# A change to a kernel

A Trainium2 kernel in Tile. Each change is traced through the code before it is run; then its result is given, and at the end why.

## The inputs

From the reference program:

~~~python
D_MODEL = 1024
BATCH = 1
SEQ = 1024
DEPTH = 1
CHUNK = 64
N_META = 16
DN_HEADS = 8
DN_DK = 128
DN_DV = 256
DN_CONV = 4
DN_QK = DN_HEADS * DN_DK
DN_V = DN_HEADS * DN_DV
SB_HEADS = 8
SB_DH = 128
SB_W = SB_HEADS * SB_DH
SB_BLOCK = 128
D_FF = -(-8 * D_MODEL // (3 * 256)) * 256
PROJ_WIDTH = 2 * DN_QK + 2 * DN_V + 2 * DN_HEADS + 3 * SB_W + 2 * D_MODEL
RMS_EPS = 1e-6
L2_EPS = 1e-6
kernel_name = 'hybrid_gdn_stickbreak_block'
_drawn_inputs = setup_inputs
def setup_inputs(seed: int = 0) -> dict:
    key = jax.random.key(seed)
    ks = jax.random.split(key, 20)
    f32 = jnp.float32
    def nrm(k, shape, fan_in):
        return jax.random.normal(k, shape, f32) * (fan_in ** -0.5)
    def gain(k, n):
        return 1.0 + 0.02 * jax.random.normal(k, (DEPTH, n), f32)
    dt = jnp.exp(jax.random.uniform(ks[7], (DEPTH, DN_HEADS), f32) * (math.log(0.1) - math.log(1e-3)) + math.log(1e-3))
    return {
        'x': jax.random.normal(ks[0], (BATCH, SEQ, D_MODEL), f32),
        'meta_tokens': jax.random.normal(ks[1], (N_META, D_MODEL), f32),
        'norm_mix_gain': gain(ks[2], D_MODEL),
        'w_in': nrm(ks[3], (DEPTH, D_MODEL, PROJ_WIDTH), D_MODEL),
        'conv_q': nrm(ks[4], (DEPTH, DN_CONV, DN_QK), DN_CONV),
        'conv_k': nrm(ks[5], (DEPTH, DN_CONV, DN_QK), DN_CONV),
        'conv_v': nrm(ks[6], (DEPTH, DN_CONV, DN_V), DN_CONV),
        'dn_a_log': jnp.log(jax.random.uniform(ks[8], (DEPTH, DN_HEADS), f32, 1.0, 16.0)),
        'dn_dt_bias': dt + jnp.log(-jnp.expm1(-dt)),
        'dn_out_norm_gain': gain(ks[9], DN_DV),
        'sb_q_norm_gain': gain(ks[10], SB_DH),
        'sb_k_norm_gain': gain(ks[11], SB_DH),
        'w_branch_dn': nrm(ks[12], (DEPTH, DN_V, D_MODEL), DN_V),
        'w_branch_sb': nrm(ks[13], (DEPTH, SB_W, D_MODEL), SB_W),
        'w_out': nrm(ks[14], (DEPTH, D_MODEL, D_MODEL), D_MODEL),
        'norm_ffn_gain': gain(ks[15], D_MODEL),
        'w_ffn_in': nrm(ks[16], (DEPTH, D_MODEL, 2 * D_FF), D_MODEL),
        'w_ffn_out': nrm(ks[17], (DEPTH, D_FF, D_MODEL), D_FF),
    }
def setup_inputs(seed=0):
    import zlib
    import numpy as np
    out = dict(_drawn_inputs(seed))
    spreads = {}
    factors = {'norm_mix_gain': 3.92,
     'dn_out_norm_gain': 8.0,
     'sb_q_norm_gain': 24.999,
     'sb_k_norm_gain': 25.452,
     'norm_ffn_gain': 12.824}
    for name, (base, spread) in spreads.items():
        noise = np.random.default_rng([zlib.crc32(name.encode()), seed]).standard_normal(out[name].shape)
        drawn = base * np.exp(spread * noise) if base else spread * noise
        out[name] = __import__('jax').numpy.asarray(drawn.astype(out[name].dtype))
    for name, factor in factors.items():
        out[name] = (out[name] * factor).astype(out[name].dtype)
    return out
~~~

## The kernel

This version passes the check below. Parts that the changes do not touch are left out, as marked.

~~~python
from contextlib import ExitStack
import numpy as np
import concourse.bass as bass
import concourse.tile as tile
from concourse import mybir
from concourse.masks import make_identity
F32 = mybir.dt.float32
R32 = mybir.dt.float32r
AF = mybir.ActivationFunctionType
ALU = mybir.AluOpType
AX = mybir.AxisListType
P = 128
D = 1024
KT = D // P
S = 1024
NM = 16
T = S + NM
NC = S // P
H = 8
DFF = 2816
NF = DFF // P
EPS = 1e-6
NK0 = 2
HSC = float(128 ** -0.5)
CONV_CHUNKS = ((0, 348), (344, 350), (690, 350))
FULL_CHUNKS = ((0, 348), (348, 346), (694, 346))
REAL_CHUNKS = ((NM, 512), (NM + 512, 512))
START_CHUNKS = ((0, 264), (260, 392), (648, 392))
PIECES = ((0, 272), (272, 384), (656, 384))
def bc(ap, shape):
    return ap.broadcast_to(shape)
def build(tc, ctx, hT, w_mix, w_ab, w_bd, w_bs, w_o, w_fi, w_fo, small, adt, outT):
    nc = tc.nc
    PS = bass.MemoryType.PSUM
    DR = bass.MemoryType.DRAM
    cp = ctx.enter_context(tc.tile_pool(name="cp", bufs=1))
    wp = ctx.enter_context(tc.tile_pool(name="wp", bufs=2))
    slab = ctx.enter_context(tc.tile_pool(name="slab", bufs=16))
    dram = ctx.enter_context(tc.tile_pool(name="dram", bufs=1, space=DR))
    dramr = ctx.enter_context(tc.tile_pool(name="dramr", bufs=3, space=DR))
    ps_st = ExitStack()
    psp = ps_st.enter_context(tc.tile_pool(name="psp", bufs=3, space=PS))
    def pool(name, bufs, side=None):
        st = ExitStack()
        return st.enter_context(tc.tile_pool(name=name, bufs=bufs, side=side, reuse_waits="tile")), st
    def pj():
        return psp.tile([P, 512], F32, tag="pj", name="pj", bufs=3)
    def ptr():
        return psp.tile([P, 512], F32, tag="ptr", name="ptr", bufs=2)
    def pch():
        return psp.tile([P, 512], F32, tag="pch", name="pch", bufs=2)
    def pout():
        return psp.tile([P, 512], F32, tag="pout", name="pout", bufs=1)
    ident = cp.tile([P, P], F32, name="ident")
    make_identity(nc, ident)
    ones = cp.tile([P, P], F32, name="ones")
    nc.gpsimd.memset(ones, 1.0)
    nhalf = cp.tile([P, 32], F32, name="nhalf")
    nc.gpsimd.memset(nhalf, -0.5)
    def pow_nhalf(out, in_):
        n = in_.shape[-1]
        nc.gpsimd.tensor_tensor(out, in_, nhalf[: in_.shape[0], :n], op=ALU.pow)
    sm = cp.tile([P, 148], F32, name="sm")
# ... lines 64 to 70 left out
    ad = cp.tile([P, 16], F32, name="ad")
    nc.sync.dma_start(ad, adt.partition_broadcast(P))
    def load_w(src, eng=None):
        wr = wp.tile([P, KT, P], F32, name="wr")
        nc.sync.dma_start(wr, src.rearrange("p (k c) -> p k c", c=P))
        wh = wp.tile([P, KT, P], R32, name="wh")
        wl = wp.tile([P, KT, P], R32, name="wl")
        nc.scalar.copy(wh, wr)
        (eng or nc.vector).tensor_tensor(wl, wr, wh.bitcast(F32), op=ALU.subtract)
        return wh, wl
    def mm3(ps, pairs):
        n = 3 * len(pairs)
        i = 0
        for (ah, al, bh, bl) in pairs:
            for (u, v) in ((ah, bh), (ah, bl), (al, bh)):
                nc.tensor.matmul(ps, u, v, start=(i == 0), stop=(i == n - 1))
                i += 1
    def projs(tiles, src, chunks):
        xh, xl = src
        for ci, (s, n) in enumerate(chunks):
            for (wh, wl), evac, m in tiles:
                ps = pj()
                mm3(ps[:m, :n], [(wh[:, k, :m], wl[:, k, :m], xh[k][:, s:s + n], xl[k][:, s:s + n])
                                 for k in range(KT)])
                evac(ci, ps[:m, :n], s, n)
    def proj(w, src, chunks, evac):
        projs([(w, evac, P)], src, chunks)
    rows_d = dram.tile([2, 9, H, P], F32, name="rows_d")
    odn_d = dram.tile([2 * H, P, S], F32, name="odn_d")
    osb_d = dram.tile([H, P, S], F32, name="osb_d")
    zs_d = dram.tile([2 * H, P, S], F32, name="zs_d")
    kt_d = dram.tile([H, P, T], F32, name="kt_d")
    kd_d = dram.tile([H, P, NC, P], F32, name="kd_d")
    tt_d = dram.tile([H, P, S], F32, name="tt_d")
    da_d = dram.tile([H, P, S], F32, name="da_d")
    h2_d = dram.tile([KT, P, S], F32, name="h2_d")
    act_d = dram.tile([NF, P, S], F32, name="act_d")
    gate_d = dram.tile([2 * KT, P, S], F32, name="gate_d")
    xh = [slab.tile([P, T], R32, tag="s", name=f"xh{k}") for k in range(KT)]
    xl = [slab.tile([P, T], R32, tag="s", name=f"xl{k}") for k in range(KT)]
# ... lines 111 to 113 left out
    p0 = p0ctx.enter_context(tc.tile_pool(name="p0", bufs=1))
    for pi, (s, n) in enumerate(PIECES):
        hx = p0.tile([P, KT, n], F32, name=f"hx{pi}")
# ... lines 117 to 119 left out
        if pi == 0:
            war = cp.tile([P, KT, 16], F32, name="war")
            nc.sync.dma_start(war, w_ab.rearrange("p (k c) -> p k c", c=16))
            wah = cp.tile([P, KT, 16], R32, name="wah")
            nc.scalar.copy(wah, war)
            wal = cp.tile([P, KT, 16], R32, name="wal")
            nc.vector.tensor_tensor(wal, war, wah.bitcast(F32), op=ALU.subtract)
            wk0 = [load_w(w_mix[8 + h], nc.gpsimd) for h in range(NK0)]
    POOLK = (2, 5)
    def sums(pi):
# ... lines 130 to 137 left out
        sq = p0.tile([P, KT, 384], F32, name="sq")
# ... lines 139 to 145 left out
        rs = p0.tile([1, 384], F32, name="rs")
# ... lines 147 to 151 left out
        rr = p0.tile([P, 4], F32, name="rr", bufs=2)
# ... lines 153 to 165 left out
    def norm(pi, prow):
# ... lines 167 to 170 left out
        row = p0.tile([P, 384], F32, name="row")
# ... lines 172 to 187 left out
    gp, gp_st = pool("gp", 2)
    sml, sml_st = pool("sml", 1)
    beta = sml.tile([P, 9, H], F32, name="beta")
    nbe = sml.tile([P, 9, H], F32, name="nbe")
    egl = sml.tile([P, 9, H], F32, name="egl")
    rka = sml.tile([P, 9, H], F32, name="rka")
    sea = sml.tile([P, 9, H], F32, name="sea")
    ttm = sml.tile([NM, H, NM], F32, name="ttm")
    dtm = sml.tile([NM, H, NM], F32, name="dtm")
    dnc, dnc_st = pool("dnc", 1)
    p1, p1_st = pool("p1", 1)
    pk, pk_st = pool("pk", 2, "right")
    bias = pk.tile([P, 9, H, 2], F32, name="bias", bufs=1)
    ekd = pk.tile([P, 9, H], F32, name="ekd", bufs=1)
    def chain(*gens):
        for g in gens:
            yield from g
    def merge(*gens):
        gens = list(gens)
        while gens:
            for g in list(gens):
                if next(g, merge) is merge:
                    gens.remove(g)
    blk = dnc.tile([P, 8], F32, name="blk")
    nc.gpsimd.affine_select(out=blk, in_=ones[:, :8], pattern=[[-16, 8]], compare_op=ALU.is_ge,
                            fill=0.0, base=0, channel_multiplier=1)
    nc.gpsimd.affine_select(out=blk, in_=blk, pattern=[[16, 8]], compare_op=ALU.is_ge,
                            fill=0.0, base=15, channel_multiplier=-1)
    id16 = dnc.tile([P, 16], F32, name="id16")
    nc.vector.tensor_reduce(out=id16, in_=ident.rearrange("p (b i) -> p i b", i=16), axis=AX.X, op=ALU.add)
    blk2 = dnc.tile([P, 2], F32, name="blk2")
    nc.vector.tensor_reduce(out=blk2, in_=blk.rearrange("p (k two) -> p two k", two=2), axis=AX.X, op=ALU.add)
    m16 = dnc.tile([P, 32], F32, name="m16")
# ... lines 221 to 223 left out
    def gates(n):
        for _ in range(n):
            j = next(gi)
            spill_tile(72 + j, gate_d[j], False)
            yield
    def spill_tile(m, dst, silu):
        w = load_w(w_mix[m])
        def ev(ci, ps, s, n):
            gt = gp.tile([P, 512], F32, name="gt")
            nc.scalar.activation(gt, ps, AF.Sigmoid)
            if silu:
                nc.vector.tensor_tensor(gt, gt, ps, op=ALU.mult)
            nc.sync.dma_start(dst[:, ci * 512:(ci + 1) * 512], gt)
        proj(w, xn, REAL_CHUNKS, ev)
    def conv_evac(y, m):
        def ev(ci, ps, s, n):
            o = s if ci == 0 else s + 4
            e = s + n
            nc.scalar.activation(y[:, o:e], ps[:, o - s:n], AF.Copy, scale=cw[:, m, 3:4])
            for j in (2, 1, 0):
                sh = 3 - j
                oo = max(o, sh)
                nc.vector.scalar_tensor_tensor(y[:, oo:e], ps[:, oo - s - sh:n - sh], cw[:, m, j:j + 1],
                                               y[:, oo:e], op0=ALU.mult, op1=ALU.add)
            sg = gp.tile([P, 512], F32, tag="gt", name="sg")
            nc.scalar.activation(sg[:, :e - o], y[:, o:e], AF.Sigmoid)
            nc.vector.tensor_tensor(y[:, o:e], y[:, o:e], sg[:, :e - o], op=ALU.mult)
        return ev
    def conv_tile(y, m):
        proj(load_w(w_mix[m]), xn, CONV_CHUNKS, conv_evac(y, m))
    def tokview(t):
        return t.rearrange("p (n t) -> p n t", t=P)
    full = p1.tile([P, P], F32, name="full")
    nc.gpsimd.affine_select(out=full, in_=ones, pattern=[[1, P]], compare_op=ALU.is_ge,
                            fill=0.0, base=0, channel_multiplier=-1)
    suf = p1.tile([P, P], F32, name="suf")
    nc.gpsimd.affine_select(out=suf, in_=ones, pattern=[[-1, P]], compare_op=ALU.is_gt,
                            fill=0.0, base=0, channel_multiplier=1)
    loc = p1.tile([P, P], F32, name="loc")
    nc.gpsimd.tensor_copy(loc, full)
    nc.gpsimd.memset(loc[0:64, 64:128], 0.0)
    b2m = p1.tile([P, P], F32, name="b2m")
    nc.gpsimd.memset(b2m, 0.0)
    nc.gpsimd.tensor_copy(b2m[0:64, 0:64], suf[0:64, 0:64])
    nc.gpsimd.tensor_scalar(out=b2m[64:128, 64:128], in0=full[64:128, 64:128], scalar1=-1.0, scalar2=None,
                            op0=ALU.mult)
    abT = p1.tile([16, T], F32, name="abT")
    def ev_ab(ci, ps, s, n):
        nc.scalar.copy(abT[:, s:s + n], ps)
    yk0 = [pk.tile([P, T], F32, name="yk", bufs=3) for h in range(NK0)]
    projs([((wah, wal), ev_ab, 16)] + [(wk0[h], conv_evac(yk0[h], 8 + h), P) for h in range(NK0)],
          xn, START_CHUNKS)
    pab = ptr()
    for n in range(NC):
        nc.tensor.transpose(pab[:, n * 16:(n + 1) * 16], abT[:, NM + n * P:NM + (n + 1) * P], ident[:16, :16])
    nc.tensor.transpose(pab[:16, 128:144], abT[:, 0:NM], ident[:16, :16])
    ab = p1.tile([P, 9, 16], F32, name="ab")
    nc.vector.memset(ab, 0.0)
    nc.vector.tensor_copy(ab[:, 0:8, :], pab[:, 0:128].rearrange("p (n c) -> p n c", c=16))
    nc.vector.tensor_copy(ab[:16, 8, :], pab[:16, 128:144])
    sh = (P, 9, H)
    a = p1.tile([P, 9, H], F32, name="a")
    nc.vector.tensor_tensor(a, ab[:, :, 0:8], bc(ad[:, 8:16].unsqueeze(1), sh), op=ALU.add)
    nab = p1.tile([P, 9, H], F32, name="nab")
    nc.vector.scalar_tensor_tensor(nab, a, -1.0, a, op0=ALU.mult, op1=ALU.min)
    e = p1.tile([P, 9, H], F32, name="e")
    nc.scalar.activation(e, nab, AF.Exp)
    u = p1.tile([P, 9, H], F32, name="u")
    nc.vector.tensor_scalar(out=u, in0=e, scalar1=2.0, scalar2=None, op0=ALU.add)
    nc.vector.reciprocal(u, u)
    nc.vector.tensor_tensor(u, u, e, op=ALU.mult)
    u2 = p1.tile([P, 9, H], F32, name="u2")
    nc.vector.tensor_tensor(u2, u, u, op=ALU.mult)
    lnu = p1.tile([P, 9, H], F32, name="lnu")
    nc.vector.tensor_scalar(out=lnu, in0=u2, scalar1=1.0 / 19, scalar2=None, op0=ALU.mult)
    for c in (17, 15, 13, 11, 9, 7, 5, 3):
        nc.vector.scalar_tensor_tensor(lnu, lnu, 1.0 / c, u2, op0=ALU.add, op1=ALU.mult)
    nc.vector.scalar_tensor_tensor(lnu, lnu, 1.0, u, op0=ALU.add, op1=ALU.mult)
    nc.vector.tensor_scalar(out=lnu, in0=lnu, scalar1=2.0, scalar2=None, op0=ALU.mult)
    nc.vector.scalar_tensor_tensor(lnu, a, 0.0, lnu, op0=ALU.max, op1=ALU.add)
    na = p1.tile([P, 8], F32, name="na")
    nc.scalar.activation(na, ad[:, 0:8], AF.Exp)
    nc.vector.tensor_scalar(out=na, in0=na, scalar1=-1.0, scalar2=None, op0=ALU.mult)
    g = p1.tile([P, 9, H], F32, name="g")
    nc.vector.memset(g, 0.0)
    nc.vector.tensor_tensor(g[:, 0:8, :], lnu[:, 0:8, :], bc(na.unsqueeze(1), (P, 8, H)), op=ALU.mult)
    nc.vector.tensor_tensor(g[:16, 8, :], lnu[:16, 8, :], na[:16], op=ALU.mult)
    nc.scalar.activation(beta, ab[:, :, 8:16], AF.Sigmoid)
    gf = g.rearrange("p n h -> p (n h)")
    pg = ptr()
    for j, m in enumerate((loc, b2m, full, suf, ones)):
        nc.tensor.matmul(pg[:, j * 72:(j + 1) * 72], m, gf, start=True, stop=True)
    def pgv(j):
        return pg[:, j * 72:(j + 1) * 72].rearrange("p (n h) -> p n h", h=H)
    gl = p1.tile([P, 72], F32, name="gl")
    nc.vector.tensor_copy(gl, pg[:, 0:72])
    nc.vector.tensor_scalar(out=bias[:, :, :, 0], in0=pgv(0), scalar1=-1.0, scalar2=None, op0=ALU.mult)
    nc.vector.tensor_copy(bias[:, :, :, 1], pgv(1))
    eg = p1.tile([P, 9, H], F32, name="eg")
    nc.scalar.activation(eg, pgv(2), AF.Exp)
    nc.scalar.activation(ekd, pgv(3), AF.Exp)
# ... lines 325 to 329 left out
    rws = p1.tile([72, 2, P], F32, name="rws")
    nc.scalar.copy(rws, prw[:72, 0:256].rearrange("p (a b) -> p a b", b=P))
    nc.sync.dma_start(rows_d.rearrange("a n h t -> (n h) a t"), rws)
    growm = p1.tile([NM, H, NM], F32, name="growm")
    nc.sync.dma_start(growm, rows_d[0, 8, :, 0:NM].partition_broadcast(NM))
    nc.vector.tensor_tensor(growm, growm, bc(bias[:16, 8, :, 0].unsqueeze(2), (NM, H, NM)), op=ALU.add)
    nc.gpsimd.affine_select(out=growm, in_=growm, pattern=[[0, H], [1, NM]], compare_op=ALU.is_ge,
                            fill=-1e30, base=0, channel_multiplier=-1)
    nc.scalar.activation(dtm, growm, AF.Exp)
    p1_st.close()
# ... lines 340 to 342 left out
    def keys_rows(h):
        gr = pk.tile([P, NC, P], F32, name="gr")
        nc.sync.dma_start(gr, rows_d[0, 0:NC, h, :].partition_broadcast(P))
        kst[h] = {"gr": gr}
    def keys_bias(h):
        gr = kst[h]["gr"]
        g4 = gr.rearrange("p n (a b) -> p n a b", a=2)
        nc.vector.tensor_tensor(g4, g4, bc(bias[:, 0:NC, h, :].unsqueeze(3), (P, NC, 2, 64)), op=ALU.add)
        nc.gpsimd.affine_select(out=gr, in_=gr, pattern=[[0, NC], [1, P]], compare_op=ALU.is_ge,
                                fill=-1e30, base=0, channel_multiplier=-1)
    def keys_exp(h):
        gr = kst[h]["gr"]
        nc.scalar.activation(gr, gr, AF.Exp)
    def keys_tr(h):
        yk = ykt[h]
        kT = pk.tile([P, NC, P], F32, name="kT")
        so = pk.tile([P, 9], F32, name="so")
        nc.gpsimd.memset(so[:, 8:9], 0.0)
        sq = pk.tile([P, P], F32, name="sqx", bufs=1)
# ... lines 362 to 375 left out
    def keys_norm(h):
        so = kst[h]["so"]
        rk = rka[:, :, h]
        nc.gpsimd.tensor_scalar(out=rk, in0=so, scalar1=EPS, scalar2=None, op0=ALU.add)
        nc.gpsimd.tensor_tensor(rk, rk, nhalf[:, :9], op=ALU.pow)
        sr_ = pk.tile([P, 9], F32, name="rk")
        nc.gpsimd.tensor_tensor(sr_, rk, beta[:, :, h], op=ALU.mult)
        nc.gpsimd.tensor_tensor(sea[:, :, h], rk, ekd[:, :, h], op=ALU.mult)
        nc.gpsimd.tensor_tensor(nbe[:, :, h], nbe[:, :, h], rk, op=ALU.mult)
        kst[h]["s"] = sr_
    def keys_kk(h):
        yk = ykt[h]
        ks = [yk[:, NM + n * P:NM + (n + 1) * P] for n in range(NC)]
        pkk = [pch() for q in range(2)]
        for q in range(2):
            for j in range(4):
                nc.tensor.matmul(pkk[q][:, j * P:(j + 1) * P], ks[4 * q + j], ks[4 * q + j], start=True, stop=True)
        pm = pout()
        nc.tensor.matmul(pm[:16, 0:16], yk[:, 0:NM], yk[:, 0:NM], start=True, stop=True)
        kst[h].update(pkk=pkk, pm=pm)
    def keys_row(h):
        prk = ptr()
        nc.tensor.transpose(prk[:9, :P], kst[h]["s"], ident)
        rkr = pk.tile([9, P], F32, name="rkr")
        nc.scalar.copy(rkr, prk[:9, :P])
        rkd = dramr.tile([T], F32, name="rkd")
        nc.sync.dma_start(rkd[0:NM].unsqueeze(0), rkr[8:9, 0:NM])
        nc.sync.dma_start(rkd[NM:T].rearrange("(n t) -> n t", t=P), rkr[0:8, :])
        kst[h]["rkd"] = rkd
    def keys_lt(h):
        k = kst[h]
        gr = k["gr"]
        nc.vector.tensor_tensor(gr, gr, bc(rka[:, 0:NC, h].unsqueeze(2), (P, NC, P)), op=ALU.mult)
        lt = ap_.tile([P, NC, P], F32, name="lt", bufs=3)
# ... lines 410 to 412 left out
        cmpd = pk.tile([P, 9, 16], F32, name="cmpd")
# ... lines 414 to 417 left out
    def keys_rowx(h):
        k = kst[h]
        nc.sync.dma_start(da_d[h], k["gr"].rearrange("p n t -> p (n t)"))
        rowx = pk.tile([P, T], F32, name="rowx", bufs=1)
        nc.sync.dma_start(rowx, k["rkd"].partition_broadcast(P))
        k["rowx"] = rowx
    def keys_kd(h):
        kT = kst[h]["kT"]
        nc.vector.tensor_tensor(kT, kT, bc(sea[:, 0:NC, h].unsqueeze(2), (P, NC, P)), op=ALU.mult)
    def keys_kd_store(h):
        nc.sync.dma_start(kd_d[h], kst[h]["kT"])
    def keys_scale(h):
        k = kst[h]
        lt, cmpd, rowx = k["lt"], k["cmpd"], k["rowx"]
        nc.vector.tensor_tensor(lt, lt, tokview(rowx[:, NM:]), op=ALU.mult)
        nc.vector.tensor_tensor(cmpd[:16, 8, :], cmpd[:16, 8, :], rowx[:16, 0:16], op=ALU.mult)
        tmp = pk.tile([P, NC, 8, 16], F32, name="tmp", bufs=1)
        nc.vector.tensor_tensor(tmp, lt.rearrange("p n (b i) -> p n b i", i=16),
                                bc(blk.unsqueeze(1).unsqueeze(3), (P, NC, 8, 16)), op=ALU.mult)
        k["tmp"] = tmp
    def keys_diag(h):
        k = kst[h]
        nc.vector.tensor_reduce(out=k["cmpd"][:, 0:NC, :], in_=k["tmp"].rearrange("p n b i -> p n i b"),
                                axis=AX.X, op=ALU.add)
    def keys_diag_store(h):
        ld = dramr.tile([8, 16 * 144], F32, name="ld")
        nc.sync.dma_start(ld.rearrange("b (j f) -> (b j) f", j=16), kst[h]["cmpd"].rearrange("p n i -> p (n i)"))
        kst[h]["ld"] = ld
    def keys_diag_load(h):
        lrep = ap_.tile([P, 16, 9, 16], F32, name="lrep")
        for b in range(8):
            nc.sync.dma_start(lrep[b * 16:(b + 1) * 16].rearrange("p j n i -> p (j n i)"),
                              kst[h]["ld"][b].partition_broadcast(16))
        kst[h]["lrep"] = lrep
    def keys_c(h, part):
        k = kst[h]
        lrep = k["lrep"]
        if part == 0:
            X = k["X"] = ap_.tile([P, 9, 16], F32, name="X")
            nc.vector.tensor_copy(X, bc(id16.unsqueeze(1), (P, 9, 16)))
        X = k["X"]
        for j in ((0, 1, 2, 3, 4, 5), (6, 7, 8, 9, 10, 11, 12, 13, 14))[part]:
            w = 15 - j
            pr = ap_.tile([P, 9, 16], F32, name="pr", bufs=1)
# ... lines 462 to 467 left out
        t32 = ap_.tile([P, NC, 32], F32, name="t32")
# ... lines 469 to 472 left out
    tmf = [ap_.tile([P, NC, P], F32, name=f"tmf{i}", bufs=1) for i in range(2)]
    ttu = [ap_.tile([P, NC, 64], F32, name=f"ttu{i}", bufs=1) for i in range(2)]
    for t_ in (*tmf, *ttu):
        nc.gpsimd.memset(t_, 0.0)
    BL = [slice(32 * b, 32 * b + 32) for b in range(4)]
    lo, up = slice(0, 64), slice(64, P)
    def keys_c2(h):
        lt, t32 = kst[h]["lt"], kst[h]["t32"]
        tm, tu = tmf[h % 2], ttu[h % 2]
        def ps32(t, n):
            return t[:, 32 * n:32 * n + 32]
        def vw(t, w=32):
            return t.rearrange("p (n t) -> p n t", t=w)
# ... lines 486 to 489 left out
        m32 = ap_.tile([P, NC, 32], F32, name="m32")
# ... lines 491 to 496 left out
        xm = ap_.tile([P, NC, 32], F32, name="xm")
# ... lines 498 to 513 left out
        x32 = ap_.tile([P, NC, 32], F32, name="x32")
# ... lines 515 to 535 left out
        x64 = ap_.tile([P, NC, 64], F32, name="x64")
# ... lines 537 to 545 left out
    def dn_conv(h, js):
        for j in js:
            if (h, j) not in ycv:
                ycv[h, j] = cv.tile([P, T], F32, name=f"y{j}")
                conv_tile(ycv[h, j], h if j == 0 else 16 + 2 * h + j - 1)
    dst_ = {}
    dpp = {}
    def dn_prep(h):
        de = dpp[h % 2]
        kt = de.tile([P, T], F32, name="kt", bufs=1)
        nc.sync.dma_start(kt, kt_d[h])
        tm = dq.tile([P, NC, P], F32, name="tm")
        nc.sync.dma_start(tm.rearrange("p n t -> p (n t)"), tt_d[h])
        da = dq.tile([P, NC, P], F32, name="da")
        nc.sync.dma_start(da.rearrange("p n t -> p (n t)"), da_d[h])
        er = dq.tile([P, NC, P], F32, name="er")
# ... lines 562 to 567 left out
        sqq = dq.tile([P, S], F32, name="sqx")
# ... lines 569 to 572 left out
        cq = de.tile([P, 8], F32, name="cq", bufs=1)
# ... lines 574 to 576 left out
        cq2 = de.tile([P, 8], F32, name="cq2", bufs=1)
        nc.gpsimd.tensor_tensor(cq2, cq, cq, op=ALU.mult)
        qd = de.tile([P, NC, P], F32, name="qd", bufs=1)
        nc.gpsimd.tensor_tensor(qd, tokview(yq[:, NM:]), er, op=ALU.mult)
        ka = dq.tile([P, NC, 2, P], F32, name="ka")
        mt = de.tile([P, NC, 2, P], F32, name="mt", bufs=1)
# ... lines 583 to 604 left out
        kdm = dp.tile([NM, P], F32, name="kdm", bufs=1)
        nc.vector.tensor_scalar(out=kdm, in0=pm[:16, 0:128], scalar1=sea[:16, 8, h:h + 1], scalar2=None,
                                op0=ALU.mult)
        vbm = dp.tile([NM, 256], F32, name="vbm", bufs=1)
# ... lines 609 to 615 left out
        Sst = dp.tile([P, 256], F32, name="S", bufs=3)
        nc.vector.tensor_copy(Sst, ps0[:, 0:256])
        vb = dp.tile([P, NC, 256], F32, name="vb")
# ... lines 619 to 628 left out
    def dn_scan(h):
        ks, Sst, vb, qd, mt, cq, cq2 = dst_.pop(h)
        for hf in range(2):
            osb = dp.tile([P, 4, 256], F32, name="osb")
            so = dp.tile([P, 4], F32, name="so")
            for j in range(4):
# ... lines 635 to 637 left out
                rt = dp.tile([P, 256], F32, name="rt")
                nc.vector.scalar_tensor_tensor(rt, pks[:, 0:256], nbe[:, n, h:h + 1], vb[:, n, :],
                                               op0=ALU.mult, op1=ALU.add)
                if n < NC - 1:
                    pds = pch()
                    nc.tensor.matmul(pds[:, 0:256], mt[:, n, 0, :], rt, start=True, stop=True)
                    S2 = dp.tile([P, 256], F32, name="S", bufs=3)
                    nc.vector.scalar_tensor_tensor(S2, Sst, egl[:, n, h:h + 1], pds[:, 0:256],
                                                   op0=ALU.mult, op1=ALU.add)
                po = pout()
                nc.tensor.matmul(po[:, 0:256], qd[:, n, :], Sst, start=True, stop=False)
                nc.tensor.matmul(po[:, 0:256], mt[:, n, 1, :], rt, start=False, stop=True)
                if n < NC - 1:
                    Sst = S2
                nc.scalar.activation(osb[:, j, :], po[:, 0:256], AF.Square, accum_out=so[:, j:j + 1])
                nc.scalar.copy(osb[:, j, :], po[:, 0:256])
                yield
            f = dp.tile([P, 4], F32, name="f")
            nc.gpsimd.tensor_tensor(f, so, cq2[:, hf * 4:hf * 4 + 4], op=ALU.mult)
            nc.gpsimd.tensor_scalar(out=f, in0=f, scalar1=1.0 / 256, scalar2=EPS, op0=ALU.mult, op1=ALU.add)
            pow_nhalf(f, f)
            nc.gpsimd.tensor_tensor(f, f, cq[:, hf * 4:hf * 4 + 4], op=ALU.mult)
            for j in range(4):
                nc.vector.tensor_scalar(out=osb[:, j, :], in0=osb[:, j, :], scalar1=f[:, j:j + 1], scalar2=None,
                                        op0=ALU.mult)
            yield
            for v in range(2):
                zt = dp.tile([P, 512], F32, name="zt")
                nc.sync.dma_start(zt, zs_d[2 * h + v, :, hf * 512:(hf + 1) * 512])
                pot = ptr()
                for j in range(4):
                    nc.tensor.transpose(pot[:, j * P:(j + 1) * P], osb[:, j, v * P:(v + 1) * P], ident)
                nc.vector.scalar_tensor_tensor(zt, pot, dng[:, v:v + 1], zt, op0=ALU.mult, op1=ALU.mult)
                nc.sync.dma_start(odn_d[2 * h + v, :, hf * 512:(hf + 1) * 512], zt)
            yield
    ykt = dict(enumerate(yk0))
    def spill_evac(dst, silu):
        def ev(ci, ps, s, n):
            gt = gp.tile([P, 512], F32, name="gt")
            nc.scalar.activation(gt, ps, AF.Sigmoid)
            if silu:
                nc.vector.tensor_tensor(gt, gt, ps, op=ALU.mult)
            nc.sync.dma_start(dst[:, ci * 512:(ci + 1) * 512], gt)
        return ev
    def key_tile(h):
        ykt[h] = pk.tile([P, T], F32, name="yk", bufs=3)
        return conv_evac(ykt[h], 8 + h)
    def dn_tile(j):
        ycv[0, j] = cv.tile([P, T], F32, name=f"y{j}")
        return conv_evac(ycv[0, j], 0 if j == 0 else 16 + j - 1)
    fill = [(32 + j, REAL_CHUNKS, lambda j=j: spill_evac(zs_d[j], True)) for j in range(2 * H)]
    fill += [(72 + j, REAL_CHUNKS, lambda j=j: spill_evac(gate_d[j], False)) for j in (next(gi) for _ in range(8))]
    keyt = [(8 + h, CONV_CHUNKS, lambda h=h: key_tile(h)) for h in range(NK0, H)]
    dnt = [(0 if j == 0 else 16 + j - 1, CONV_CHUNKS, lambda j=j: dn_tile(j)) for j in range(3)]
    seq = fill[:7]
    for h, kt_ in enumerate(keyt):
        seq += [kt_] + fill[7 + 2 * h:9 + 2 * h]
    seq += fill[19:22] + dnt + fill[22:]
    due = {}
    def at(slot, fn, *args):
        due.setdefault(max(slot, 0), []).append((fn, args))
    c2s = {}
    def c2_step(h):
        if h not in c2s:
            c2s[h] = keys_c2(h)
        next(c2s[h], None)
    for h in range(H):
        b = 7 * h
        late_ = 3 * (h == 0)
        at(b - 4, keys_rows, h)
        at(b + 1 + late_, keys_bias, h)
        at(b + 2 + late_, keys_exp, h)
        at(b + 4, keys_tr, h)
        at(b + 5, keys_norm, h)
        at(b + 5, keys_kk, h)
        at(b + 6, keys_row, h)
        at(b + 6, keys_lt, h)
        at(b + 7, keys_rowx, h)
        at(b + 7, keys_kd, h)
        at(b + 8, keys_kd_store, h)
        at(b + 10, keys_scale, h)
        at(b + 11, keys_diag, h)
        at(b + 12, keys_diag_store, h)
        at(b + 13, keys_diag_load, h)
        at(b + 15, keys_c, h, 0)
        at(b + 16, keys_c, h, 1)
        for i in range(7):
            at(b + 17 + i, c2_step, h)
        at(b + 25, c2_step, h)
    PE_STEPS = (keys_tr, keys_kk, keys_row, c2_step)
    wraw, wsp = {}, {}
    def w_raw(i):
        if i < len(seq):
            wraw[i] = wp.tile([P, KT, P], F32, name="wr")
            nc.sync.dma_start(wraw[i], w_mix[seq[i][0]].rearrange("p (k c) -> p k c", c=P))
    def w_cast(i):
        if i < len(seq):
            wr = wraw.pop(i)
            wh = wp.tile([P, KT, P], R32, name="wh")
            wl = wp.tile([P, KT, P], R32, name="wl")
            nc.scalar.copy(wh, wr)
            nc.vector.tensor_tensor(wl, wr, wh.bitcast(F32), op=ALU.subtract)
            wsp[i] = wh, wl
    ET = mybir.EngineType
    w_raw(0)
    w_raw(1)
    w_cast(0)
    slot = 0
    with tc.manual_schedule(engines={ET.PE, ET.DVE, ET.Activation, ET.Pool, ET.SP}):
        for i, (m, chunks, mk) in enumerate(seq):
            ev = mk()
            wh, wl = wsp.pop(i)
            for ci, (s, n) in enumerate(chunks):
                ps = pj()
                mm3(ps[:, :n], [(wh[:, k], wl[:, k], xh[k][:, s:s + n], xl[k][:, s:s + n]) for k in range(KT)])
                if ci == 0:
                    w_raw(i + 2)
                steps = due.pop(slot, [])
                for fn, args in sorted(steps, key=lambda x: x[0] in PE_STEPS):
                    fn(*args)
                ev(ci, ps[:, :n], s, n)
                if ci == 0:
                    w_cast(i + 1)
                slot += 1
        for k in sorted(due):
            for fn, args in due[k]:
                fn(*args)
    pk_st.close()
    dpp[0], dpe_st = pool("dpe", 1, "right")
    dq, dq_st = pool("dq", 1, "right")
    first = dn_prep(0)
    for _ in range(4):
        next(first)
    ap_st.close()
    dp, dp_st = pool("dp", 2)
    dpp[1] = dp
    merge(first)
    for h in range(H - 1):
        merge(dn_scan(h), dn_prep(h + 1))
    dq_st.close()
    dpe_st.close()
    sr, sr_st = pool("sr", 1, "right")
    def split_pool(dst_h, dst_l, src):
        nc.scalar.copy(dst_h, src)
        nc.vector.tensor_tensor(dst_l, src, dst_h.bitcast(F32), op=ALU.subtract)
    sst, vst = {}, {}
    def meta_tile(px, name, n):
        t = px.tile([80, n, P], R32, name=name)
        nc.gpsimd.memset(t.bitcast(F32), 0.0)
        return t
    vms = [meta_tile(sr, f"vm{i}", 1)[:, 0] for i in range(2)]
    wms = []
    def sb_prep(h):
        sx = sl_[0] if h % 2 else sr
        qh = sx.tile([P, S], R32, name="qh")
        ql = sx.tile([P, S], R32, name="ql")
        kh = sx.tile([P, T], R32, name="kh")
        kl = sx.tile([P, T], R32, name="kl")
        w = load_w(w_mix[56 + h])
        ky = sr.tile([P, T], F32, name="ky")
        sqk = sr.tile([P, T], F32, name="sqk")
        def ev_k(ci, ps, s, n):
            nc.scalar.copy(ky[:, s:s + n], ps)
            nc.scalar.activation(sqk[:, s:s + n], ps, AF.Square)
# ... lines 802 to 807 left out
        rk = sr.tile([P, 9], F32, name="rk")
        nc.vector.tensor_scalar(out=rk, in0=pn[:, 0:9], scalar1=1.0 / 128, scalar2=EPS, op0=ALU.mult, op1=ALU.add)
        pow_nhalf(rk, rk)
        yield
        w = load_w(w_mix[48 + h])
        sqq = sr.tile([P, T], F32, name="sqk")
        def ev_q(ci, ps, s, n):
            c = slice(ci * 512, (ci + 1) * 512)
            nc.scalar.activation(sqq[:, c], ps, AF.Square)
            nc.scalar.activation(qh[:, c], ps, AF.Copy, scale=sbqg)
            nc.vector.scalar_tensor_tensor(ql[:, c], ps, sbqg, qh[:, c].bitcast(F32),
                                           op0=ALU.mult, op1=ALU.subtract)
# ... lines 820 to 822 left out
        rkr = gp.tile([P, 512], F32, tag="gt", name="rkr")[:9, :P]
        nc.scalar.copy(rkr, prk[:9, :P])
        rkd = dramr.tile([T], F32, name="rkd")
        nc.sync.dma_start(rkd[0:NM].unsqueeze(0), rkr[8:9, 0:NM])
        nc.sync.dma_start(rkd[NM:T].rearrange("(n t) -> n t", t=P), rkr[0:8, :])
        rkrow = sr.tile([P, T], F32, name="rkrow")
# ... lines 829 to 834 left out
        cq = sx.tile([P, 8], F32, name="cq")
# ... lines 836 to 838 left out
        ncq = sx.tile([P, 8], F32, name="ncq")
# ... lines 840 to 842 left out
        if h % 2 == 0:
            ws = []
            for k0 in (0, 4):
                wr = wp.tile([P, KT, P], F32, name="wr")
                for j in range(2):
                    nc.sync.dma_start(wr[:, j::2], w_mix[64 + h + j, :, k0 * P:(k0 + 4) * P]
                                      .rearrange("p (k c) -> p k c", c=P))
                wh = wp.tile([P, KT, P], R32, name="wh")
                wl = wp.tile([P, KT, P], R32, name="wl")
# ... lines 852 to 854 left out
            for j in range(2):
                px = sl_[0] if j and h % 4 else sr
                vs.append([px.tile([P, NC, P], R32, name=f"v{x}{j}") for x in "hl"] + [vms[(h // 2 % 2 + 1) * j]])
# ... lines 858 to 877 left out
    def sb_att(h):
# ... lines 879 to 881 left out
        for pr in range(NC // 2):
            nb = 2 * pr + 2
            wth = sl.tile([P, NC, 2, P], R32, name="wth")
            wtl = sl.tile([P, NC, 2, P], R32, name="wtl")
            wm = wms[pr % 2]
            for half in range(2):
                i = 2 * pr + half
                K = NM + P * (i + 1)
                nch = -(-K // 512)
                step = (-(-K // nch) + 1) // 2 * 2
                spt = sl.tile([P, T], F32, name="spt", bufs=3)
                kpt = sl.tile([P, T + 2], F32, name="kpt", bufs=2)
# ... lines 894 to 901 left out
                nc.gpsimd.affine_select(out=spt[:, dg], in_=spt[:, dg], pattern=[[-1, P]], compare_op=ALU.is_gt,
                                        fill=0.0, base=0, channel_multiplier=1)
                nc.gpsimd.affine_select(out=kpt[:, dg], in_=kpt[:, dg], pattern=[[-1, P]], compare_op=ALU.is_gt,
                                        fill=1.0, base=0, channel_multiplier=1)
                nc.gpsimd.memset(kpt[:, K:K + 1], 1.0)
                nc.vector.tensor_tensor_scan(out=kpt[:, 0:K][:, ::-1], data0=kpt[:, 0:K][:, ::-1],
# ... lines 908 to 931 left out
            ot = sl.tile([P, 256], F32, name="ot", bufs=2)
# ... lines 933 to 948 left out
    Q = ("11", "12", "21", "22")
    HS = (slice(0, 512), slice(512, 1024))
    def quad(q):
        return 4 * (q[0] == "2"), HS[q[1] == "2"]
    def sub(out, a, b, eng=None):
        (eng or nc.vector).tensor_tensor(out, a, b, op=ALU.subtract)
    def add(out, a, b, eng=None):
        (eng or nc.vector).tensor_tensor(out, a, b, op=ALU.add)
    def mul(out, a, b, eng=None):
        (eng or nc.vector).tensor_tensor(out, a, b, op=ALU.mult)
    def v4(t):
        return t.rearrange("p (a b) -> p a b", a=2)
    def ent(ts, k):
        return ts[k // 2][:, k % 2]
    def sblock(pool_, name):
        w_ = T if pool_ is slab else S
        return [[v4(pool_.tile([P, w_], R32, tag="s", name=f"{name}{i}{j}")[:, :1024]) for j in range(2)]
                for i in range(2)]
    def split2(b, i, src, eng=None):
        n = src.shape[1]
        hi, lo_ = b[i]
        nc.scalar.copy(hi[:, :n], src)
        sub(lo_[:, :n], src, hi[:, :n].bitcast(F32), eng)
    def split_of(ts, kh, name, pool_=None, eng=None):
        b = sblock(pool_ or slab, name)
        for i, t in enumerate(ts):
            split2(b, i, t[:, :min(2, kh - 2 * i)], eng)
        return b
    wsn = [0]
    def w_split(src):
        n = src.shape[1]
        wsn[0] += 1
        t = wp.tile([P, KT, P], R32, tag=("wh", "wl")[wsn[0] % 2], name="ws")
        hi, lo_ = t[:, 0:n], t[:, 4:4 + n]
        nc.scalar.copy(hi, src)
        sub(lo_, src, hi.bitcast(F32))
        return hi, lo_
    def mmw(ps, w, b, kh, more=False):
        n = 3 * kh
        i = 0
        for k in range(kh):
            bh, bl = (t[:, k % 2] for t in b[k // 2])
            for (x, y) in ((w[0][:, k], bh), (w[0][:, k], bl), (w[1][:, k], bh)):
                nc.tensor.matmul(ps, x, y, start=(i == 0 and not more), stop=(i == n - 1),
                                 skip_group_check=more)
                i += 1
    mgp, mg_st = pool("mgp", 1, "right")
    tpr, tpr_st = pool("tpr", 2, "right")
    mg = {q: [v4(mgp.tile([P, S], F32, name=f"mg{q}{i}")) for i in range(2)] for q in Q}
    late = {}
    def branch_plain(k0):
        bs = []
        for k in range(k0, k0 + 4):
            r = (tpr.tile([P, S], F32, name="stg") if k0 else
                 wp.tile([P, KT, P], F32, tag="wr", name="stg").rearrange("p k c -> p (k c)"))
            nc.sync.dma_start(r, odn_d[k])
            hi = slab.tile([P, T], R32, tag="s", name="sh")[:, :S]
            nc.scalar.copy(hi, r)
            lo_ = slab.tile([P, T], R32, tag="s", name="sl")[:, :S]
# ... lines 1008 to 1010 left out
        for m in range(KT):
            r = wp.tile([P, KT, P], F32, tag="wr", name="wr")
# ... lines 1013 to 1023 left out
    def bank(t, p=0):
        if "psf" not in late:
            return ((pj, pj, pj, pout) if t == "pa" else (ptr, ptr, pch, pch))[p]()
        psf = late["psf"]
        return psf.tile([P, 512], F32, tag=t, name=t)
    def xt(i):
        return v4(late["xp"].tile([P, S], F32, tag=f"x{i}", name="x"))
    def wt(i):
        return late["lp"].tile([P, 2, 4, P], F32, tag=f"w{i}", name="w").rearrange("p a k c -> p a (k c)")
    BQ, AQ = ("11", "21", "12", "22"), ("11", "12", "21", "22")
    def g_load(bsrc, b0, asrc, a0, kh, bt, at, steps=range(4)):
        def load_b(q):
            if bsrc is not None:
                r, hs = b0 + kh * (q[0] == "2"), HS[q[1] == "2"]
                for i, t in enumerate(bt[q]):
                    n = min(2, kh - 2 * i)
                    nc.sync.dma_start(t[:, :n], bsrc[r + 2 * i:r + 2 * i + n, :, hs].rearrange("k p s -> p k s"))
        def load_a(q):
            m, k = 4 * (q[0] == "2"), (a0 + kh * (q[1] == "2")) * P
            for i, t in enumerate(at[q]):
                nc.sync.dma_start(t[:, :, 0:kh * P],
                                  asrc[m + 2 * i:m + 2 * i + 2, :, k:k + kh * P].rearrange("m p x -> p m x"))
# ... lines 1046 to 1053 left out
    def wino_steps(kh, B, A, evac, s2=None):
        gx = nc.gpsimd
        X, Y = {}, {}
        def stage(name, ws, b, acc, more=False):
            for p in range(4):
                w = w_split(ent(ws, p)[:, 0:kh * P].rearrange("p (k c) -> p k c", c=P))
                if not more:
                    acc[p] = bank("pa" if acc is X else "pb", p)
                mmw(acc[p], w, b, kh, more)
                evac(name, p, acc[p])
        def bop(f, o, a, b, eng=None):
            for i in range(2):
                n = min(2, kh - 2 * i)
                f(B[o][i][:, :n], B[a][i][:, :n], B[b][i][:, :n], eng)
        def aop(f, o, a, b, eng=None):
            for x, y, z in zip(o, a, b):
                f(x[:, :, 0:kh * P], y[:, :, 0:kh * P], z[:, :, 0:kh * P], eng)
# ... lines 1071 to 1079 left out
        s2 = s2 or [wp.tile([P, KT, P], F32, tag="wr", name="s2").rearrange("p (a k) c -> p a (k c)", a=2)
# ... lines 1081 to 1097 left out
    def wino(*args):
        merge(wino_steps(*args))
    def u_tiles():
        return [v4(late["lp"].tile([P, S], F32, tag=f"u{i}", name="u")) for i in range(2)]
    def accumulate(C, final):
        parts = {"1": ("11",), "2": ("11",), "6": ("12",), "7": ("22",), "4": ("21",), "5": ("22",), "3": ("12",)}
        last = {"2": "11", "4": "21", "5": "22", "3": "12"}
        def evac(name, p, ps):
            for q in parts[name]:
                c = ent(C[q], p)
                add(c, c, ps)
            if name in last:
                final(last[name], p)
        return evac
    def gate(j, q, p):
        r, hs = quad(q)
        g_ = late["g"]()
        nc.sync.dma_start(g_, gate_d[j * KT + r + p, :, hs])
        return g_
    def gate_dn(q, p):
        c = ent(mg[q], p)
        mul(c, c, gate(0, q, p), nc.gpsimd if q == "21" else None)
    def sb_evac(u):
        v = []
        def gated(q, p, t, eng=None):
            mul(t, t, gate(1, q, p), eng)
            c = ent(mg[q], p)
            add(c, c, t, nc.gpsimd)
        def tmp():
            return late["g"]()
        def evac(name, p, ps):
# ... lines 1129 to 1137 left out
            elif name == "7":
                if p % 2 == 0:
                    v.append(v4(wp.tile([P, KT, P], F32, tag="wr", name="v").rearrange("p k c -> p (k c)")))
# ... lines 1141 to 1153 left out
    def slots(bs, ws):
        return ({q: [xt(i) for i in s_] for q, s_ in zip(("11", "21", "12", "22"), bs)},
                {q: [wt(i) for i in s_] for q, s_ in zip(("11", "12", "21", "22"), ws)})
# ... lines 1157 to 1162 left out
    bt = {"11": [v4(slab.tile([P, T], F32, tag="s", name="b11r")[:, :S]) for i in range(2)]}
    at = {"11": [v4(tpr.tile([P, S], F32, name="stg")) for i in range(2)]}
# ... lines 1165 to 1173 left out
    late.update(xp=xp, lp=lp, g=lambda: lp.tile([P, S], F32, tag=f"u{next(gn) % 2}", name="gt")[:, :512])
    for bq, aq, i in (("21", "12", B2), ("12", "21", B3), ("22", "22", B4)):
        bt[bq] = [xt(k) for k in i]
        at[aq] = [wt(k) for k in i]
# ... lines 1178 to 1181 left out
    late["psf"] = ctx.enter_context(tc.tile_pool(name="psf", bufs=4, space=PS, reuse_waits="tile"))
    tpr_st.close()
    lg, lg_st = pool("lg", 1)
    late.update(g=lambda: lg.tile([P, 512], F32, tag="g", name="g", bufs=5))
# ... lines 1186 to 1189 left out
    ssq = [lh.tile([P, 512], F32, name=f"ssq{i}") for i in range(2)]
# ... lines 1191 to 1198 left out
    def h2_final(q, p):
        r, hs = quad(q)
        i = int(q[1]) - 1
        c = ent(h2[q], p)
        nc.sync.dma_start(h2_d[r + p, :, hs], c)
        if not started[i]:
            started[i] = True
            nc.scalar.activation(ssq[i], c, AF.Square)
        else:
            sq = lh.tile([P, 512], F32, name="sq2", bufs=1)
            nc.scalar.activation(sq, c, AF.Square)
            add(ssq[i], ssq[i], sq, nc.vector if p == 3 and q != "11" else nc.gpsimd)
    def norm2_sum(i):
        pss = bank(("pa", "pb")[i])
        for j in range(4):
            nc.tensor.matmul(pss[:, j:j + 1], ssq[i][:, j * P:(j + 1) * P], ones[:, 0:1], start=True, stop=True)
        r2 = lh.tile([P, 4], F32, name="r2", bufs=2)
        nc.vector.tensor_scalar(out=r2, in0=pss[:, 0:4], scalar1=1.0 / D, scalar2=EPS, op0=ALU.mult, op1=ALU.add)
        pow_nhalf(r2, r2)
        return r2
    def norm2_row(r2, i):
        prow = bank(("pa", "pb")[i])
        for j in range(4):
            nc.tensor.matmul(prow[:, j * P:(j + 1) * P], bc(r2[:, j:j + 1], (P, P)), ident, start=True, stop=True)
        return prow
    def norm2_scale(q, prow):
        for k in range(4):
            c = ent(h2[q], k)
            nc.vector.scalar_tensor_tensor(c, c, gffn[:, 4 * (q[0] == "2") + k:4 * (q[0] == "2") + k + 1], prow,
                                           op0=ALU.mult, op1=ALU.mult)
    first_half = {}
    def h2_next(q, p):
        h2_final(q, p)
        if q == "22":
            nc.scalar.activation(ent(h2[q], p), ent(h2[q], p), AF.Copy, scale=gffn[:, 4 + p:5 + p])
        if q == "22" and p == 2:
            first_half["r"] = norm2_sum(0)
        if q == "12" and p == 0:
            row = norm2_row(first_half["r"], 0)
            for q_, n in (("11", "b11"), ("21", "b21")):
                norm2_scale(q_, row)
                first_half[n] = split_of(h2[q_], 4, n)
    wino(*g_load(None, 0, w_o, 0, 4, mg, wt_), accumulate(h2, h2_next))
    b11, b21 = first_half["b11"], first_half["b21"]
    def product(w, b, tag="pb"):
        ps = bank(tag)
        mmw(ps, w, b, 4)
        return ps
    def load_raw(src, t):
        nc.sync.dma_start(t, src)
        return t.rearrange("p (k c) -> p k c", c=P)
    fst = {}
    LEAD = 4
    def raw_tile(j):
        if j < 0:
            return wp.tile([P, KT, P], F32, tag="wr", name="wr").rearrange("p k c -> p (k c)")
        return fw.tile([P, S], F32, tag=f"wr{j}", name="wr")
    def raw_pair(f):
        a, b = (0, 1) if f % 2 else (-1, -1)
        return load_raw(w_fi[f], raw_tile(a)), load_raw(w_fi[NF + f], raw_tile(b))
    def ffn_a(f):
        raw = (load_raw(w_fi[f], raw_tile(-1)),) if f < LEAD else raw_pair(f)
        w1, w2 = w_split(raw[0][:, 0:4]), w_split(raw[0][:, 4:8])
        ac = fw.tile([P, S], F32, name="ac", bufs=5)
        px = product(w1, b11, "pa")
        nc.scalar.copy(ac[:, HS[1]], px)
        py = product(w2, b21)
        add(ac[:, HS[0]], ac[:, HS[1]], py)
        fst[f] = (raw if f >= LEAD else None, ac, px)
    def ffn_b(f):
# ... lines 1269 to 1271 left out
        def comb(op, a, b):
            r = fw.tile([P, 4, P], F32, tag="sc", name="sc", bufs=3)
            nc.gpsimd.tensor_tensor(r, a, b, op=op)
            return r
        def gate(hs, v):
            nc.scalar.activation(v, ac[:, hs], AF.Sigmoid)
            mul(ac[:, hs], ac[:, hs], v)
# ... lines 1279 to 1290 left out
        py = product(w5, t1)
# ... lines 1292 to 1309 left out
    rows = lh.tile([P, 512], F32, name="rows")
    nc.scalar.copy(rows, row)
    norm2_scale("12", row)
    def each(f, o, a, b, dst, eng=None):
        for i in range(2):
            if f:
                f(h2[o][i], h2[a][i], h2[b][i], eng)
            split2(dst, i, h2[o][i], eng)
# ... lines 1318 to 1333 left out
    XW = (-1, -1)
# ... lines 1335 to 1337 left out
    def ft(n):
        return v4(late["fo"].tile([P, S], F32, tag=n, name=n))
    def fslots(gi, steps):
        f0, kh, bs, ws = plan[gi]
        tiles = [[v4(raw_tile(-1)) if i < 0 else xt(i) if i < 8 else ft(f"b{i}") for i in s_]
                 for k in steps for s_ in (bs[k], ws[k])]
        bt = {BQ[k]: tiles[2 * j] for j, k in enumerate(steps)}
        at = {AQ[k]: tiles[2 * j + 1] for j, k in enumerate(steps)}
        g_load(act_d, f0, w_fo, f0, kh, bt, at, steps)
        return bt, at
# ... lines 1348 to 1360 left out
    def out_final(q, p):
        r, hs = quad(q)
        nc.sync.dma_start(outT[:, r + p, hs], ent(h3[q], p))
# ... lines 1364 to 1378 left out
def _layout(inputs):
    f = {k: np.asarray(v) for k, v in inputs.items()}
    def mt(w):
        k, m = w.shape
        return np.ascontiguousarray(
            w.reshape(k // P, P, m // P, P).transpose(2, 1, 0, 3)).reshape(m // P, P, (k // P) * P)
    hT = np.concatenate([f["meta_tokens"], f["x"][0]], axis=0).T
    hT = np.ascontiguousarray(hT.reshape(KT, P, T).transpose(1, 0, 2))
    w_in = f["w_in"][0]
    w_mix = mt(np.concatenate([w_in[:, 0:6144], w_in[:, 6160:]], axis=1))
    w_ab = np.ascontiguousarray(w_in[:, 6144:6160].reshape(KT, P, 16).transpose(1, 0, 2)).reshape(P, KT * 16)
    conv = np.concatenate([f["conv_q"][0], f["conv_k"][0], f["conv_v"][0]], axis=1)
    cw = conv.reshape(4, 32, P).transpose(2, 1, 0).reshape(P, 128)
    def col(v):
        return v.reshape(-1, P).T
# ... lines 1394 to 1397 left out
    return {
        "hT": hT, "w_mix": w_mix, "w_ab": w_ab, "w_bd": mt(f["w_branch_dn"][0]), "w_bs": mt(f["w_branch_sb"][0]),
        "w_o": mt(f["w_out"][0]), "w_fi": mt(f["w_ffn_in"][0]), "w_fo": mt(f["w_ffn_out"][0]),
        "small": np.ascontiguousarray(small), "adt": adt,
    }
TCOPT = dict(schedule_with_timeline_sim=True)
_ORDER = ("hT", "w_mix", "w_ab", "w_bd", "w_bs", "w_o", "w_fi", "w_fo", "small", "adt")
def _program(arrays):
    import concourse.bacc as bacc
    nc = bacc.Bacc("TRN2", target_bir_lowering=False, num_devices=1)
    args = [nc.dram_tensor(f"in_{n}_dram", arrays[n].shape, F32, kind="ExternalInput").ap() for n in _ORDER]
    out = nc.dram_tensor("out_0_dram", (P, KT, S), F32, kind="ExternalOutput").ap()
    with tile.TileContext(nc, **TCOPT) as tc, ExitStack() as ctx:
        build(tc, ctx, *args, out)
    return nc
def kernel(**inputs):
    from concourse.bass_utils import run_bass_kernel_spmd
    arrays = {k: np.ascontiguousarray(v) for k, v in _layout(inputs).items()}
    nc = _program(arrays)
    r = run_bass_kernel_spmd(nc, [{f"in_{k}_dram": v for k, v in arrays.items()}], core_ids=[0])
    o = np.asarray(r.results[0]["out_0_dram"])
    return np.ascontiguousarray(o.transpose(2, 1, 0)).reshape(1, S, D)
~~~

## The check

Each version is built for the chip and then run in the instruction-level simulator with its race detector on. The run must end, and the outputs must be finite and agree with the reference within bounds. A version can fail by a data race, a semaphore race, a deadlock, NaN or inf, wrong values, a read of memory that it has not written, or a refusal by the build. The simulator fills memory that was never written with NaN and refuses most reads of bytes that still belong to an earlier tile. Tile gives a tile its slot at its first write; tiles of one tag take their slots in the order in which the code first writes them, while other ready work may be reordered; a deadlock over slots is found when the kernel is built.

## Change 1, to the kernel above

~~~diff
--- before.py
+++ after.py
@@ -273,6 +273,7 @@
     yk0 = [pk.tile([P, T], F32, name="yk", bufs=3) for h in range(NK0)]
     projs([((wah, wal), ev_ab, 16)] + [(wk0[h], conv_evac(yk0[h], 8 + h), P) for h in range(NK0)],
           xn, START_CHUNKS)
+    w_first = load_w(w_mix[32])
     pab = ptr()
     for n in range(NC):
         nc.tensor.transpose(pab[:, n * 16:(n + 1) * 16], abT[:, NM + n * P:NM + (n + 1) * P], ident[:16, :16])
@@ -689,10 +690,10 @@
     fill += [(72 + j, REAL_CHUNKS, lambda j=j: spill_evac(gate_d[j], False)) for j in (next(gi) for _ in range(8))]
     keyt = [(8 + h, CONV_CHUNKS, lambda h=h: key_tile(h)) for h in range(NK0, H)]
     dnt = [(0 if j == 0 else 16 + j - 1, CONV_CHUNKS, lambda j=j: dn_tile(j)) for j in range(3)]
-    seq = fill[:7]
+    seq = fill[:6]
     for h, kt_ in enumerate(keyt):
-        seq += [kt_] + fill[7 + 2 * h:9 + 2 * h]
-    seq += fill[19:22] + dnt + fill[22:]
+        seq += [kt_] + fill[6 + 2 * h:8 + 2 * h]
+    seq += fill[18:21] + dnt + fill[21:]
     due = {}
     def at(slot, fn, *args):
         due.setdefault(max(slot, 0), []).append((fn, args))
@@ -702,7 +703,7 @@
             c2s[h] = keys_c2(h)
         next(c2s[h], None)
     for h in range(H):
-        b = 7 * h
+        b = 12 + 7 * (h - NK0) if h >= NK0 else 6 * h
         late_ = 3 * (h == 0)
         at(b - 4, keys_rows, h)
         at(b + 1 + late_, keys_bias, h)
@@ -719,11 +720,11 @@
         at(b + 11, keys_diag, h)
         at(b + 12, keys_diag_store, h)
         at(b + 13, keys_diag_load, h)
-        at(b + 15, keys_c, h, 0)
-        at(b + 16, keys_c, h, 1)
+        at(b + 17, keys_c, h, 0)
+        at(b + 18, keys_c, h, 1)
         for i in range(7):
-            at(b + 17 + i, c2_step, h)
-        at(b + 25, c2_step, h)
+            at(b + 19 + i, c2_step, h)
+        at(b + 27, c2_step, h)
     PE_STEPS = (keys_tr, keys_kk, keys_row, c2_step)
     wraw, wsp = {}, {}
     def w_raw(i):
@@ -739,9 +740,8 @@
             nc.vector.tensor_tensor(wl, wr, wh.bitcast(F32), op=ALU.subtract)
             wsp[i] = wh, wl
     ET = mybir.EngineType
-    w_raw(0)
+    wsp[0] = w_first
     w_raw(1)
-    w_cast(0)
     slot = 0
     with tc.manual_schedule(engines={ET.PE, ET.DVE, ET.Activation, ET.Pool, ET.SP}):
         for i, (m, chunks, mk) in enumerate(seq):
~~~

### Trace

1. Hunks in order.
 - H1 adds `w_first = load_w(w_mix[32])` after the START_CHUNKS `projs`. It touches wp tags `wr`, `wh`, `wl` (bufs=2).
 - H2 makes `seq` start with `fill[:6]`, so the later slices move down by one.
 - H3 sets `b` to 0, 6, 12, 19, 26, 33, 40, 47 instead of 7h. This moves the `due` slots of every keys step.
 - H4 moves `keys_c` to b+17 and b+18, and `c2_step` to b+19..b+25 and b+27. It touches `lrep`, `X`, `t32`, `lt` and the PSUM tags used by `keys_c2`.
 - H5 replaces `w_raw(0)` and `w_cast(0)` with `wsp[0] = w_first`. It touches `wraw` and `wsp`.

2. H1 and H5, data. Is the preloaded weight the right one? `fill[0]` is `(32 + 0, REAL_CHUNKS, ...)` and `seq[0]` is `fill[0]`, so m = 32. `load_w` performs the same DMA, `nc.scalar.copy(wh, wr)` and subtract that `w_raw` and `w_cast` perform, and it returns `(wh, wl)`. The loop does `wh, wl = wsp.pop(0)`. In trip 0, `w_raw(2)` and `w_cast(1)` run, and `wraw.pop(1)` finds the entry from `w_raw(1)`. Nothing asks for `wraw[0]`. Right data, and every key exists.

3. H1, slots. The two `wk0` loads fill both buffers of each wp tag. Their last readers are the matmuls of `projs`, which are written before H1, so the third `wr`, `wh` and `wl` wait only on earlier work. `w_raw(1)` then takes the other `wr`. `w_raw(2)` reuses the `wr` of `w_first`, whose readers are its own cast and subtract. `w_cast(2)` in trip 1 reuses the `wh` of `w_first`, last read by the slot 1 matmuls, which precede it. There is no cycle, and the space does not grow. The operands are those of the existing helper: Activation copies and Vector subtracts, both in SBUF.

4. H2, coverage. `seq` now holds fills 0–5, six key tiles each followed by two fills (6–17), fills 18–20, `dnt`, then 21–23. That is 24 fills, each exactly once. Slots: 24·2 + 9·3 = 75, numbered 0..74. Key tile h=2 starts at slot 12, h=3 at 12+3+4 = 19, and h=7 at 47. These equal `b`, so the projection of head h occupies b..b+2 and `keys_tr` at b+4 comes after it. Heads 0 and 1 use `yk0`, already written. No read precedes its producer.

5. H3, the closer spacing of heads 0, 1, 2, 3 (6, 6, 7). These bounded tags are checked by hand.
 - `gr` (2): gr(0) in slot 0, gr(1) in 2, gr(2) in 8. gr(0) is last read by `keys_rowx` in slot 7. gr(3) comes in 15, and gr(1) is done in 13. Closed with one slot to spare.
 - Head 0: bias in slot 4, exp in 5, `keys_lt` in 6. In order.
 - `kT` (2): written in 4, 10, 16; kT(0) is stored in 8.
 - `rowx` (1): written in 7, 13, 19; read in 10, 16.
 - `tmp` (1): slots 10/11, 16/17, 22/23.
 - `cmpd` (2): 6, 12, 18; cmpd(0) is stored in 12.
 - `yk` (3): yk(3) is written from slot 19, and yk(0) is last read in slot 5.
 - `rkd` and `ld`, in the DRAM pool `dramr`, live one slot.

6. H4, lower stages. `lrep` is loaded at b+13 and read until b+18. The next head loads at b+19 at the earliest, so even one buffer would serve. `X` lives from b+17 to b+18, and the next one starts at b+23. The part 0 call precedes the part 1 call for every head.

7. H4, absolute times. For h≥2, 12+7(h−2)+19 = 7h+17, the same c2 slot as before; the last call is in slot 74, the last slot. Head 0 runs in 19..25 and 27, head 1 in 25..31 and 33, head 2 in 31..37 and 39. Each generator still gets eight calls, so the `tt_d` write is reached as before. `tmf[h % 2]` of head 0 is done in 27, before head 2 begins in 31; head 1 is done in 33, before head 3 begins in 38. Closed.

8. `lt` (bufs=3) is the first tight tag. lt(3) is allocated in `keys_lt` at slot 25, lt(4) at 32, lt(5) at 39. `keys_lt` is not in `PE_STEPS`, so it runs before the `c2_step` calls of its slot. Does a c2 call in or after slot 25 still read lt(0)? Calls 6 (slot 25) and 7 (slot 27) would. For head 1, only call 7 (slot 33) falls after slot 32; for head 2, only call 7 in slot 39. Before the change, lt(h+3) came at 7h+27, after the last call at 7h+25. A read of lt(0) in call 6 or 7 would put the DVE order in a cycle. The matmul lines of `keys_c2` are partly left out. The visible order is m32, xm, x32, x64, with only nine lines after `x64` is allocated, so the late calls appear to deal with `x64` and the final tile. The printed lines show no `lt` read there, though they cannot exclude one.

9. PSUM `pch` (bufs=2). `keys_kk` takes both and a `pout`, and `keys_lt` one slot later frees them. Does a c2 call hold a `pch` across that pair? In the old order, kk(h+2) shared a slot with call 2 and `keys_lt` ran just before call 3. Now, for h≥2, it shares a slot with call 0 (7h+17) and `keys_lt` comes before call 1. kk(h+3) at 7h+24 falls between calls 6 and 7. For head 0, kk(3) in slot 24 shares with call 5; for head 1, kk(4) in 31 shares with call 6. Within one slot the lower head is inserted first, so the c2 call precedes kk. A `pch` left unread over such a yield might deadlock the build. Which bank getter `keys_c2` uses and where it yields are left out, so no cycle can be shown.

10. PSUM `ptr` (bufs=2). `keys_row` takes one and reads it at once with `nc.scalar.copy(rkr, ...)`. tr(3) is in slot 23 and tr(4) in slot 30, next to calls 4 and 5 of heads 0 and 1. A single tile held by c2 leaves one bank to rotate; two held would not. That is again unseen.

11. Races and hazards. All reordered accesses go through pool tiles or DRAM tiles with tracked dependencies, and no manual semaphore is touched. The Trainium skill's PSUM page requires two engines on one bank and quadrant to be kept apart; each new neighbour uses its own full-bank tile, so that is satisfied. The arithmetic is unchanged, so wrong values have no source.

12. Weighing. Weights, slot counts and the tags checked in steps 5 and 6 close. What remains is deadlock, through `lt` in slot 25 (the riskiest new timing) or through `pch` held over a yield of `keys_c2`. Both need hidden lines. The printed `bufs=3` on `lt` and the position of `x64` near the end of `keys_c2` favour early release. The forecast is a pass, with deadlock at build as the alternative.

Verdict before the run: it passes the check (chance of passing: 70 in 100).

### Result

The version passed the check.

## Why change 1 passed

A near version deadlocked:

~~~text
DeadlockException: Deadlock detected!
Tile gr_1024 (needed by I-1025, InstDMACopy from kernel.py::346) is waiting for a slot of tag 'gr' (without tag= or offset=, a tile's tag is its name) of pool 'pk' (bufs=2); all of that tag's slots are held by gr_766, gr_801.
Tile gt_1103 (needed by I-1104, InstActivation from kernel.py::678) is waiting for a slot of tag 'gt' (without tag= or offset=, a tile's tag is its name) of pool 'gp' (bufs=2); all of that tag's slots are held by gt_1033, gt_1071.
If the tiles on a line above must be live at the same time, raise bufs= for their tag or give some of them another tag.
  line 1416, in kernel: nc = _program(arrays)
[cut]
~~~

From that version to this one:

~~~diff
--- before.py
+++ after.py
@@ -691,8 +691,8 @@
     keyt = [(8 + h, CONV_CHUNKS, lambda h=h: key_tile(h)) for h in range(NK0, H)]
     dnt = [(0 if j == 0 else 16 + j - 1, CONV_CHUNKS, lambda j=j: dn_tile(j)) for j in range(3)]
-    seq = fill[:5]
+    seq = fill[:6]
     for h, kt_ in enumerate(keyt):
-        seq += [kt_] + fill[5 + 2 * h:7 + 2 * h]
-    seq += fill[17:21] + dnt + fill[21:]
+        seq += [kt_] + fill[6 + 2 * h:8 + 2 * h]
+    seq += fill[18:21] + dnt + fill[21:]
     due = {}
     def at(slot, fn, *args):
@@ -704,5 +704,5 @@
         next(c2s[h], None)
     for h in range(H):
-        b = 10 + 7 * (h - NK0) if h >= NK0 else 5 * h
+        b = 12 + 7 * (h - NK0) if h >= NK0 else 6 * h
         late_ = 3 * (h == 0)
         at(b - 4, keys_rows, h)
~~~

The tightest printed place is `gr`, two buffers in `pk`. `keys_rows(h)` writes it at b-4, and `keys_rowx(h)` reads it last at b+7 with the store `nc.sync.dma_start(da_d[h], ...)`. Both are SP DMAs inside `tc.manual_schedule`, which includes `ET.SP`, so their written order stands. The rule, from the code and the message: a third `gr` may be loaded only after head 0's store is written.

`b = 12 + 7 * (h - NK0) if h >= NK0 else 6 * h` keeps it. `gr(2)` loads in slot 8, after the store in slot 7; `gr(3)` loads in 15, after 13. From head 2 on, the spacing of 7 puts the load at b+10, after b+7.

The near version had `10 + 7 * (h - NK0)` and `5 * h`. `gr(2)` then loads in slot 6 while `gr(0)` waits for its store in slot 7, behind that load on SP. The message names this: `gr_1024`, needed by an `InstDMACopy`, waits while `gr_766` and `gr_801` hold both slots. `gt_1103` is likely a consequence, since the `spill_evac` stores that free `gt` also go out on SP. The `seq` edit moves key tile 2 from slot 10 to 12 to match `b`; it does not set the `gr` distance by itself.

On a chip. No chip run of this version is shown, and a pass in the simulator leaves that open.

The trace in hindsight. The forecast was right. Step 5 decided it: load in slot 8, last read in slot 7, "one slot to spare". The near version loads one slot before that read instead.
Step 3 is false in "Their last readers are the matmuls" for `wr`: it is last read by the subtract in `load_w`.
Step 8 is false in "`lt` (bufs=3) is the first tight tag": `gr` is tight earlier, at slot 8. Step 12 repeats this by ranking `lt` riskiest.
Steps 8, 9 and 10 rested on left-out lines of `keys_c2`. The build settles that no slot cycle arises through `lt`, `pch` or `ptr`. What `keys_c2` holds over its yields stays unprinted.

To carry over. When the spacing of software-pipelined heads is shortened under a manual schedule, compute for each tag the slot of the write that reuses a buffer against the slot of the old tile's last read, stores on the same queue included, and rank the risks by that margin.
